# A change to a kernel

A Trainium2 kernel in raw Bass. Each change is traced through the code before it is run; then its result is given, and at the end why.

## The inputs

From the reference program:

~~~python
D_MODEL = 1024
BATCH = 1
SEQ = 512
DEPTH = 2
DEC_BATCH = 1
DEC_SEQ = 32
PAST_LEN = 1024
CHUNK = 64
N_MIXERS = 2
N_SB_LAYERS = (DEPTH + N_MIXERS - 1) // N_MIXERS
N_RW_LAYERS = DEPTH // N_MIXERS
SB_HEADS = 16
SB_HEAD_DIM = D_MODEL // SB_HEADS
Q_BLOCK = 128
RW_HEAD_DIM = 64
RW_HEADS = D_MODEL // RW_HEAD_DIM
RW_DECAY_LORA = max(32, int(round(1.8 * D_MODEL ** 0.5 / 32)) * 32)
RW_AAA_LORA = max(32, int(round(1.8 * D_MODEL ** 0.5 / 32)) * 32)
RW_MV_LORA = max(32, int(round(1.3 * D_MODEL ** 0.5 / 32)) * 32)
RW_GATE_LORA = max(32, int(round(0.6 * D_MODEL ** 0.8 / 32)) * 32)
RW_GN_EPS = 64e-5
N_MEM = 256
XA_HEADS = 4
XA_HEAD_DIM = D_MODEL // XA_HEADS
FFN_HIDDEN = ((8 * D_MODEL // 3 + 255) // 256) * 256
NORM_EPS = 1e-6
kernel_name = 'hybrid_stickbreak_rwkv7_stream'
~~~

The reference program's inputs, by name, type and shape:

~~~text
x_prompt: float32 [1, 512, 1024]
x_sample: float32 [1, 32, 1024]
mem_prompt: float32 [1, 256, 1024]
cache_sb_k: float32 [1, 1, 1024, 16, 64]
cache_sb_v: float32 [1, 1, 1024, 16, 64]
state_rwkv_wkv: float32 [1, 1, 16, 64, 64]
state_rwkv_shift: float32 [1, 1, 1024]
cache_mem_k: float32 [2, 1, 256, 4, 256]
cache_mem_v: float32 [2, 1, 256, 4, 256]
norm_mix: float32 [2, 1024]
norm_xattn: float32 [2, 1024]
norm_ffn: float32 [2, 1024]
norm_mem: float32 [2, 1024]
norm_final: float32 [1024]
sb_w_qkv: float32 [1, 1024, 3072]
sb_w_o: float32 [1, 1024, 1024]
rw_mu: float32 [1, 6, 1024]
rw_w_r: float32 [1, 1024, 1024]
rw_w_k: float32 [1, 1024, 1024]
rw_w_v: float32 [1, 1024, 1024]
rw_w_o: float32 [1, 1024, 1024]
rw_w0: float32 [1, 1024]
rw_w1: float32 [1, 1024, 64]
rw_w2: float32 [1, 64, 1024]
rw_a0: float32 [1, 1024]
rw_a1: float32 [1, 1024, 64]
rw_a2: float32 [1, 64, 1024]
rw_v0: float32 [0, 1024]
rw_v1: float32 [0, 1024, 32]
rw_v2: float32 [0, 32, 1024]
rw_g1: float32 [1, 1024, 160]
rw_g2: float32 [1, 160, 1024]
rw_k_k: float32 [1, 1024]
rw_k_a: float32 [1, 1024]
rw_r_k: float32 [1, 16, 64]
rw_lnx_w: float32 [1, 1024]
rw_lnx_b: float32 [1, 1024]
xa_w_q: float32 [2, 1024, 1024]
xa_w_kv: float32 [2, 1024, 2048]
xa_w_o: float32 [2, 1024, 1024]
ffn_w_gate_up: float32 [2, 1024, 5632]
ffn_w_down: float32 [2, 2816, 1024]
~~~

## The kernel

This version passes the check below. Parts that the changes do not touch are left out, as marked.

~~~python
from contextlib import ExitStack, contextmanager
import numpy as np
import concourse.bass as bass
from concourse import mybir
F32 = mybir.dt.float32
F32R = mybir.dt.float32r
I32 = mybir.dt.int32
BF16 = mybir.dt.bfloat16
ALU = mybir.AluOpType
ACT = mybir.ActivationFunctionType
AX_X = mybir.AxisListType.X
P = 128
D = 1024
KT = D // P
SEQ = 512
DEC = 32
T = SEQ + DEC
HALF = T // 2
PAST = 1024
NMEM = 256
HD = 64
PAIRS = D // P
# ... lines 23 to 47 left out
        self.bank = lambda q: 2 * q
# ... lines 49 to 84 left out
        self.psum = ctx.enter_context(nc.psum_tensor("psum", [P, 8, 512], F32))
# ... lines 86 to 94 left out
        for sem in self.slot_emptied:
# ... lines 96 to 105 left out
    def sem(self, name, primed=False):
        self.stage_sems.append(self.nc.alloc_semaphore(f"{name}_{self.stages}"))
        if primed:
            self.nc.sync.sem_inc(self.stage_sems[-1], PRIMED)
        return self.stage_sems[-1]
# ... lines 111 to 251 left out
class Follow:
    def __init__(self, c, name, x, job, closing, gain=None, high=None, low=None):
        self.c, self.x, self.job, self.closing = c, x, job, closing
        self.gain, self.high_part, self.low_part = gain, high, low
        self.sq = [c.flat(9, T, at=i * T) for i in range(2)]
        self.total, self.inv, self.root = (c.flat(9, T, at=i * T) for i in (3, 4, 5))
# ... lines 258 to 298 left out
class Norm:
    def __init__(self, c, name, x, gain, parts, tokens=T):
# ... lines 301 to 304 left out
        self.inv, self.root = c.flat(9, tokens, at=4 * T), c.flat(9, tokens, at=5 * T)
# ... lines 306 to 348 left out
def project(c, job, nxt, by_vector, by_scalar, beside=None, norm=None, by_pool=None, starts=None):
# ... lines 350 to 356 left out
    with c.stage() as block:
# ... lines 358 to 370 left out
        def _(dve):
            if job.parts:
                split_and_empty(c, dve, job, {u: emptying(dve, e, u) for u, e in by_vector.items()}, beside, norm)
            elif by_vector:
# ... lines 375 to 397 left out
def scaled_to(c, dst, norm, scale=1.0):
    nc = c.nc
    def emit(s):
        def run(it, ps):
            out = dst[:, bass.ds(it * RING + s, 1), :]
            out = halves(out) if dst.shape[-1] == T else out.rearrange("p o t -> p (o t)")
# ... lines 404 to 433 left out
def constants(c, rows, vectors):
    nc = c.nc
    c.ident = c.tile("ident", [P, P])
# ... lines 437 to 443 left out
    with c.stage() as block:
# ... lines 445 to 451 left out
        def _(pool):
            for t, v in ((c.ident, 1.0), (c.ones, 1.0), (c.later, -1.0)):
# ... lines 454 to 456 left out
            sel.keep(pool, c.ident[:], [[-1, P]], ALU.is_equal, 0, 1)
            sel.keep(pool, c.later[:], [[-1, P]], ALU.is_ge, 0, 1)
        @block.vector
        def _(dve):
            dve.wait_ge(sel.done, sel.steps)
            nc.vector.tensor_copy(c.ident_bf[:], c.ident[:]).then_inc(cast, 1)
            nc.vector.tensor_scalar(c.later_r[:], c.later[:], HD ** 0.5, None, ALU.mult).then_inc(cast, 1)
            nc.vector.tensor_scalar(c.neg_ones_r[:], c.ones[:], -HD ** 0.5, None, ALU.mult).then_inc(cast, 1)
            nc.vector.tensor_scalar(c.barred[:], c.later[:], float(2 ** 100), None, ALU.mult).then_inc(cast, 1)
            dve.wait_ge(cast, 4)
def wkv_constants(c):
# ... lines 468 to 475 left out
    def make(pool):
        for t in (c.head_ones, c.near_mask, c.far_mask, c.in8_lo, c.to16_lo, c.to32_lo, c.to64_lo, c.ident64):
            sel.fill(pool, t, 1.0)
        sel.same_block(pool, c.head_ones, HD)
        sel.step(pool, c.nc.gpsimd.tensor_scalar(c.centre[:], c.head_ones[:], -1.0 / HD, None, ALU.mult))
        sel.step(pool, c.nc.gpsimd.tensor_tensor(c.centre[:], c.centre[:], c.ident[:], ALU.add))
# ... lines 482 to 496 left out
class Vectors:
# ... lines 498 to 511 left out
    def load(self, sp, first, end):
        for dst, src in self.loads[first:end]:
            sp.dma_start(dst, src).then_inc(self.landed, 16)
    def turn(self, pe, bank):
        c = self.c
        pe.wait_ge(self.landed, 16 * len(self.loads))
        c.nc.tensor.transpose(c.psum[:, bank, 0:P], self.stack[0], c.ident[:])
        c.nc.tensor.transpose(c.psum[:, bank, P:P + 56], self.stack[1], c.ident[0:56, 0:56]).then_inc(self.turned, 1)
    def copy(self, dve, bank):
        dve.wait_ge(self.turned, 1)
        self.c.nc.vector.tensor_copy(self.c.columns[:], self.c.psum[:, bank, 0:P + 56]).then_inc(self.copied, 1)
class Rows:
# ... lines 524 to 539 left out
    def turn(self, pe, i):
# ... lines 541 to 545 left out
        for j in range(4):
            last = self.c.nc.tensor.transpose(self.bank(i)[:, j * P:j * P + w], self.stage[0:w, m, (k + j) * P:(k + j + 1) * P], self.c.ident[0:w, 0:w])
        last.then_inc(self.turned, 1)
    def copy(self, dve, i):
        m, k = self.fills[i]
        w = self.sources[m].shape[0]
        dve.wait_ge(self.turned, i + 1)
        self.c.nc.vector.tensor_copy(self.x[:, k:k + 4, m * P:m * P + w],
                                     self.bank(i).rearrange("p (j t) -> p j t", j=4)[:, :, 0:w]).then_inc(self.copied, 1)
# ... lines 555 to 573 left out
    def make_diagonals(self, pool):
        pool.wait_ge(self.inverted, 1)
        for m in range(len(self.sources)):
            self.c.nc.gpsimd.tensor_scalar(self.diag[:, m, :], self.c.ident[:], self.inv_rows[:, m:m + 1], None, ALU.mult).then_inc(self.spread, 1)
    def spread_inverse(self, pe):
        c = self.c
        pe.wait_ge(self.spread, len(self.sources))
        for m, src in enumerate(self.sources):
            w = src.shape[0]
            last = c.nc.tensor.matmul(c.psum[:, 6 + m // 4, (m % 4) * P:(m % 4) * P + w], c.ones[0:w, :], self.diag[0:w, m, 0:w],
                                      start=True, stop=True, skip_group_check=True)
        last.then_inc(self.summed, 1)
    def copy_inverse(self, act):
        c = self.c
        act.wait_ge(self.summed, 1)
        c.nc.scalar.copy(self.inv[:, 0:SEQ], c.psum[:, 6, :]).then_inc(self.ready, 1)
        c.nc.scalar.copy(self.inv[:, SEQ:T], c.psum[:, 7, 0:DEC]).then_inc(self.ready, 1)
KEY_TILES = SEQ // P
PAST_TILES = PAST // P
PAIR_WORDS = 2 * DEC
TILE_AT = {1: 0, 3: 384, 2: 512}
NEW_AT = 768
EXP_CAP = 30.0 * HD ** 0.5
UNIT_WORDS = dict(x0=832, x1=768, y0=512, y1=512, s=PAST_TILES * 2 * DEC)
UNIT_BANK = dict(x0=0, y0=2, x1=3, y1=5, s=6)
def project_qkv(c, job, nxt, x_rows, vectors, qkv, k_rows, v_rows, k_new, v_new, by_pool, past_loads, k_stored, v_stored):
# ... lines 600 to 609 left out
    with c.stage() as block:
# ... lines 611 to 621 left out
        def _(pe):
            def turn(f):
                g, i = divmod(f, tiles)
                w = P if i < KEY_TILES else DEC
# ... lines 626 to 628 left out
                for j in range(4):
                    last = nc.tensor.transpose(bank(f)[0:w, j * P:(j + 1) * P], qkv[:, target(4 * g + j), i * P:i * P + w], c.ident[:])
# ... lines 631 to 645 left out
        def _(pool):
            nc.gpsimd.memset(x_rows.total[:, KEY_TILES:], 0.0).then_inc(cleared, 1)
            pool.wait_ge(cleared, 1)
            nc.gpsimd.memset(v_new, 0.0).then_inc(cleared, 1)
# ... lines 650 to 652 left out
        def _(dve):
            for i in range(len(x_rows.fills)):
                x_rows.copy(dve, i)
            vectors.copy(dve, 0)
# ... lines 657 to 670 left out
        def _(act):
# ... lines 672 to 680 left out
            for f in range(groups * tiles):
                g, i = divmod(f, tiles)
                cols = slice((g % 2) * 4 * P, (g % 2 + 1) * 4 * P)
                rows, new = (k_rows, k_new) if g < 2 else (v_rows, v_new)
                act.wait_ge(rows_turned, f + 1)
                if i < KEY_TILES:
                    nc.scalar.copy(rows[:, i, cols], bank(f)).then_inc(rows_copied, 1)
                else:
                    nc.scalar.copy(new[0:DEC, cols], bank(f)[0:DEC, :]).then_inc(rows_copied, 1)
                if f % (2 * tiles) == 2 * tiles - 1:
# ... lines 691 to 693 left out
                    act.dma_start(outs["sample_sb_" + n].rearrange("l b p h d -> (l b p) (h d)"), new[0:DEC, :]).then_inc(stored, 16)
# ... lines 695 to 705 left out
def stick_breaking(c, q, k, v_rows, v_new, past, o, spaces, v_stored, nxt):
# ... lines 707 to 716 left out
                return views if len(views) > 1 else views[0]
        raise AssertionError("no space")
    units = list(UNIT_WORDS)
    es = [{u: part(n) for u, n in UNIT_WORDS.items()} for _ in range(2)]
    sps, lows, highs = {}, {}, {}
    for u in ("x0", "x1", "y0", "y1"):
        sps[u], lows[u] = part(UNIT_WORDS[u], (F32, F32R))
        highs[u] = part(UNIT_WORDS[u], (F32R,))
    sps["s"] = part(UNIT_WORDS["s"])
    r_high, r_low = part(PAIR_WORDS, (F32R,)), part(PAIR_WORDS, (F32R,))
    past_kt = part(PAST)
    q_new = part(PAIRS * PAIR_WORDS).rearrange("p (k n) -> p k n", k=PAIRS)
    strict = part(P, (F32R,))
# ... lines 730 to 739 stand in the diff
            "scores_capped", "exp_taken", "log_taken", "softplus_ready", "softplus_high", "softplus_split", "sums_added", "weights_ready"))
    suffix_added, suffix_taken = c.sem("suffix_added"), c.sem("suffix_taken")
    o_done, o_copied, so_done, so_copied = c.sem("o_done"), c.sem("o_copied"), c.sem("sample_o_done"), c.sem("sample_o_copied")
    with c.stage() as block:
        @block.sync
        def _(sp):
# ... lines 746 to 752 stand in the diff
            sp.wait_ge(v_stored, 2 * 16)
        @block.gpsimd
        def _(pool):
            nc.gpsimd.memset(q_new, 0.0).then_inc(cleared, 1)
            pool.wait_ge(cleared, 1)
            for h, r in enumerate(heads):
                nc.gpsimd.tensor_copy(q_new[r, :, h * DEC:(h + 1) * DEC], q[r, :, SEQ:T]).then_inc(queries_padded, 1)
# ... lines 760 to 774 stand in the diff
                    pe.wait_ge(w_ready["x1"], p)
                for j, a in TILE_AT.items():
                    for h, r in enumerate(heads):
                        mm(zs[f"x{h}"][:, a:a + SEQ - j * P], k[r, p, j * P:(j + 1) * P], q[r, p, j * P:SEQ],
                           start=j != 3, stop=False, skip_group_check=True)
                for h in range(2):
                    for a in TILE_AT.values():
                        last = mm(zs[f"x{h}"][:, a:a + P], c.ident_bf[:], c.barred[:], start=False, stop=False, skip_group_check=True)
                for h in range(2):
                    mm(zs["x0"][:, NEW_AT + h * DEC:NEW_AT + (h + 1) * DEC], c.ident_bf[:], c.barred[:, 0:DEC], start=False, stop=False, skip_group_check=True)
                if p == 0:
                    pe.wait_ge(queries_padded, 2)
                mm(zs["x0"][0:DEC, NEW_AT:], k[:, p, SEQ:T], q_new[:, p, :], start=False, stop=False, skip_group_check=True).then_inc(scored["x"], 1)
            def scores_y(p):
# ... lines 789 to 791 left out
                for h, r in enumerate(heads):
                    mm(zs[f"y{h}"], k[r, p, 0:P], q[r, p, 0:SEQ], start=True, stop=False, skip_group_check=True)
                for h in range(2):
                    last = mm(zs[f"y{h}"][:, 0:P], c.ident_bf[:], c.barred[:], start=False, stop=False, skip_group_check=True)
                last.then_inc(scored["y"], 1)
            def scores_s(p):
                pe.wait_ge(past_kt_lo, p + 1)
                pe.wait_ge(past_kt_hi, p + 1)
                if p:
                    pe.wait_ge(suffix_taken, p)
                for t in range(PAST_TILES):
                    last = mm(zs["s"][:, t * PAIR_WORDS:(t + 1) * PAIR_WORDS], past_kt[:, t * P:(t + 1) * P], q_new[:, p, :],
                              start=t == 0, stop=False, skip_group_check=True)
                last.then_inc(scored["s"], 1)
            def sum_x(p, h):
                u = f"x{h}"
                pe.wait_ge(sp_split[u], p + 1)
                for x in (highs[u], lows[u]):
                    z, end = zs[u], x is lows[u]
                    mm(z[:, 0:512], c.later_r[:], x[:, 0:512], start=False, stop=False, skip_group_check=True)
                    mm(z[:, 512:], c.later_r[:], x[:, 512:], start=False, stop=False, skip_group_check=True)
                    mm(z[:, 128:384], c.neg_ones_r[:], x[:, 512:768], start=False, stop=False, skip_group_check=True)
                    mm(z[:, 256:384], c.neg_ones_r[:], x[:, 384:512], start=False, stop=end, skip_group_check=True)
                    last = mm(z[:, 640:768], c.neg_ones_r[:], x[:, 384:512], start=False, stop=end, skip_group_check=True)
                last.then_inc(summed[u], 1)
            def sum_y(p, h):
                u, v = f"y{h}", f"x{h}"
                pe.wait_ge(sp_split[u], p + 1)
                for x, y in ((highs[v], highs[u]), (lows[v], lows[u])):
                    z = zs[u]
                    mm(z, c.later_r[:], y, start=False, stop=False, skip_group_check=True)
                    mm(z[:, 128:], c.neg_ones_r[:], x[:, 0:384], start=False, stop=False, skip_group_check=True)
                    mm(z[:, 256:], c.neg_ones_r[:], x[:, 512:768], start=False, stop=False, skip_group_check=True)
                    last = mm(z[:, 384:], c.neg_ones_r[:], x[:, 384:512], start=False, stop=y is lows[u], skip_group_check=True)
                last.then_inc(summed[u], 1)
            def sum_s(p):
                if p == 0:
                    pe.wait_ge(strict_made, 1)
                pe.wait_ge(sp_split["s"], p + 1)
                z = zs["s"].rearrange("p (t n) -> p t n", t=PAST_TILES)
                for r, x in ((r_high, highs["x0"]), (r_low, lows["x0"])):
                    mm(z, strict, over_tiles(r), start=False, stop=False, skip_group_check=True)
                    last = mm(z, c.neg_ones_r[:], over_tiles(x[:, NEW_AT:]), start=False, stop=r is r_low, skip_group_check=True)
                last.then_inc(summed["s"], 1)
            def values(p):
                for u in ("x0", "x1", "y0", "y1"):
                    pe.wait_ge(w_ready[u], p + 1)
                for j in range(KEY_TILES):
                    for h, r in enumerate(heads):
                        e = es[p % 2][f"x{h}"][:, TILE_AT[j]:TILE_AT[j] + SEQ - j * P] if j else es[p % 2][f"y{h}"]
                        last = mm(c.psum[r, 7, j * P:SEQ], v_rows[:, j, p * P + h * HD:p * P + (h + 1) * HD], e,
                                  start=j == 0, stop=j == KEY_TILES - 1, skip_group_check=True)
# ... lines 844 to 865 stand in the diff
                sum_x(p, 1)
                sum_y(p, 1)
                if p + 1 < PAIRS:
                    scores_x(p + 1)
                sum_s(p)
# ... lines 871 to 879 stand in the diff
                dve.wait_ge(scored[u[0]], p + 1)
                if p >= 2:
                    dve.wait_ge(so_done, p - 1)
                nc.vector.tensor_scalar(es[p % 2][u], zs[u], EXP_CAP, None, ALU.min).then_inc(capped[u], 1)
            def softplus(u, p):
                dve.wait_ge(log_taken[u], p + 1)
                if p:
                    dve.wait_ge(summed["y" + u[1] if u != "s" else u], p)
                    if u == "x0":
                        dve.wait_ge(summed["s"], p)
                    if u == "s":
                        dve.wait_ge(suffix_taken, p)
                nc.vector.scalar_tensor_tensor(out=sps[u], in0=zs[u], scalar=HD ** -0.5, in1=es[p % 2][u],
                                               op0=ALU.mult, op1=ALU.max).then_inc(sp_ready[u], 1)
            def low_part(u, p):
                dve.wait_ge(sp_high[u], p + 1)
                take_low(c, lows[u], sps[u], highs[u]).then_inc(sp_split[u], 1)
            def suffixes(p):
                for i in range(3):
                    n, d = (PAST_TILES - 2 ** i) * PAIR_WORDS, 2 ** i * PAIR_WORDS
                    if i:
                        dve.wait_ge(suffix_added, 3 * p + i)
                    else:
                        dve.wait_ge(sp_ready["s"], p + 1)
                    nc.vector.tensor_tensor(sps["s"][:, 0:n], sps["s"][:, 0:n], sps["s"][:, d:d + n], ALU.add).then_inc(suffix_added, 1)
                dve.wait_ge(sp_high["s"], p + 1)
                take_low(c, r_low, sps["s"][:, 0:PAIR_WORDS], r_high).then_inc(sp_split["s"], 1)
            def take_suffix(p):
                dve.wait_ge(summed["s"], p + 1)
                nc.vector.scalar_tensor_tensor(out=es[p % 2]["s"], in0=sps["s"], scalar=-HD ** 0.5, in1=zs["s"],
# ... lines 910 to 916 stand in the diff
                split_unit(c, dve, nxt, 0, u)
            for p in range(PAIRS):
                cap("x0", p)
                if p:
                    take_suffix(p - 1)
                cap("x1", p)
                softplus("x0", p)
                cap("y0", p)
# ... lines 925 to 931 stand in the diff
                softplus("y0", p)
                softplus("x1", p)
                cap("y1", p)
                low_part("y0", p)
                low_part("x1", p)
                softplus("y1", p)
                cap("s", p)
                low_part("y1", p)
                softplus("s", p)
                suffixes(p)
            take_suffix(PAIRS - 1)
            copy_sample(PAIRS - 1)
        @block.scalar
        def _(act):
            def exp(u, p):
                act.wait_ge(capped[u], p + 1)
                nc.scalar.activation(es[p % 2][u], es[p % 2][u], ACT.Exp, scale=HD ** -0.5).then_inc(exp_taken[u], 1)
            def log(u, p):
                act.wait_ge(exp_taken[u], p + 1)
                nc.scalar.activation(es[p % 2][u], es[p % 2][u], ACT.Ln, bias=1.0).then_inc(log_taken[u], 1)
# ... lines 952 to 954 left out
            def weights(u, p):
                act.wait_ge(summed[u], p + 1)
                nc.scalar.activation(es[p % 2][u], zs[u], ACT.Exp, scale=HD ** -0.5).then_inc(w_ready[u], 1)
            def weights_s(p):
                act.wait_ge(suffix_taken, p + 1)
                e = es[p % 2]["s"]
                nc.scalar.activation(e, e, ACT.Exp, scale=HD ** -0.5).then_inc(w_ready["s"], 1)
            def copy_out(p):
                act.wait_ge(o_done, p + 1)
                nc.scalar.copy(o[:, p, 0:SEQ], c.psum[:, 7, :]).then_inc(o_copied, 1)
            for p in range(PAIRS):
                exp("x0", p)
                if p:
                    weights_s(p - 1)
                log("x0", p)
                if p:
                    copy_out(p - 1)
                high_part("x0", p)
                exp("y0", p)
# ... lines 974 to 983 stand in the diff
                log("y1", p)
                weights("x0", p)
                high_part("y1", p)
                exp("s", p)
                log("s", p)
                weights("x1", p)
                weights("y0", p)
                weights("y1", p)
                act.wait_ge(suffix_added, 3 * p + 3)
                nc.scalar.activation(r_high, sps["s"][:, 0:PAIR_WORDS], ACT.Copy).then_inc(sp_high["s"], 1)
            weights_s(PAIRS - 1)
            copy_out(PAIRS - 1)
class Memory:
# ... lines 997 to 1040 left out
    def turn(self, pe, g):
# ... lines 1042 to 1045 left out
        for k in (2 * g, 2 * g + 1):
            for m in range(NMEM // P):
                last = c.nc.tensor.transpose(self.tile(k)[:, m * P:(m + 1) * P], self.rows[:, m, k * P:(k + 1) * P], c.ident[:])
# ... lines 1049 to 1058 left out
def mix_and_query(c, name, layer, o, kv, xq, nxt, mem, norm, kv_out, kv_rows, q_out, cached, s_kt, stored, split=None):
# ... lines 1060 to 1065 left out
    with c.stage() as block:
# ... lines 1067 to 1072 left out
        def _(pe):
            def turn_rows(i):
# ... lines 1075 to 1079 left out
                for m in range(MT):
                    for j in range(4):
                        last = nc.tensor.transpose(c.psum[:, 6 + m, j * P:(j + 1) * P], kv_out[:, 4 * i + j, m * P:(m + 1) * P], c.ident[:])
                    last.then_inc(rows_turned, 1)
            def turn_cached(g):
# ... lines 1085 to 1089 left out
                for j in range(2):
                    for m in range(MT):
                        last = nc.tensor.transpose(c.psum[:, 6 + g % 2, (2 * j + m) * P:(2 * j + m + 1) * P],
                                                   cached[0][1][:, m, (2 * g + j) * P:(2 * g + j + 1) * P], c.ident[:])
# ... lines 1094 to 1142 left out
        def _(act):
            def copy_rows(i):
                for m in range(MT):
                    act.wait_ge(rows_turned, MT * i + m + 1)
                    nc.scalar.copy(kv_rows[:, m, 4 * i * P:4 * (i + 1) * P], c.psum[:, 6 + m, :]).then_inc(rows_copied, 1)
# ... lines 1148 to 1160 left out
            for g in range(4):
                act.wait_ge(cached_turned, g + 1)
                nc.scalar.copy(s_kt[:, 2 * g:2 * g + 2, :], c.psum[:, 6 + g % 2, :].rearrange("p (j n) -> p j n", j=2)).then_inc(cached_copied, 1)
            for u in range(kv.per):
                act.wait_ge(*done(c, kv, u))
                nc.scalar.copy(kv_out[:, u, :], psum_of(c, kv, u)).then_inc(c.slot_emptied[kv.slot(u)], 1)
# ... lines 1167 to 1172 left out
def cross_attention(c, name, q, kv, kv_rows, s_kt, s_v, o, scratch, rows_stored, nxt):
# ... lines 1174 to 1176 left out
    QT = SEQ // P
# ... lines 1178 to 1188 left out
    prob, prob_t = [part(QT, NMEM) for _ in range(SETS)], [part(MT, SEQ) for _ in range(SETS)]
# ... lines 1190 to 1193 left out
    lanes = [slice(g * DEC, (g + 1) * DEC) for g in range(XH)]
# ... lines 1195 to 1203 left out
    def sample_tiles(t, e):
        return t[:, e::2, SEQ:T]
    def sample_out(e):
        return c.psum[:, 6, e * P:(e + 1) * P].rearrange("p (g t) -> p g t", g=XH)
    with c.stage() as block:
# ... lines 1209 to 1212 left out
        def _(pe):
            mm, tr = nc.tensor.matmul, nc.tensor.transpose
            def score(g):
                if g >= SETS:
                    pe.wait_ge(o_low, 2 * (g - SETS) + 2)
                for i in range(QT):
                    for kk in range(2):
                        last = mm(scores(g)[:, i, :], q[:, 2 * g + kk, i * P:(i + 1) * P], kv[:, 2 * g + kk, :],
                                  start=kk == 0 and i % 2 == 0, stop=kk == 1, skip_group_check=True)
                    if i % 2:
                        last.then_inc(scored, 1)
            def score_sample():
                for kk in range(2):
                    for g, r in enumerate(lanes):
                        last = mm(c.psum[r, 6, 0:NMEM], q[:, 2 * g + kk, SEQ:T], s_kt[:, 2 * g + kk, :], start=kk == 0, stop=kk == 1,
                                  skip_group_check=True)
                last.then_inc(scored_s, 1)
            def turn(g):
                pe.wait_ge(scaled, QT * (g + 1))
                for m in range(MT):
                    for i in range(QT):
                        last = tr(bank(g, m)[:, i * P:(i + 1) * P], prob[g % SETS][:, i, m * P:(m + 1) * P], c.ident[:])
                    last.then_inc(turned, 1)
            def turn_sample():
                pe.wait_ge(scaled_s, 1)
                for m in range(MT):
                    last = tr(c.psum[:, 6, m * P:(m + 1) * P], prob_s[:, m * P:(m + 1) * P], c.ident[:])
                last.then_inc(turned_s, 1)
            def weigh(g):
                pe.wait_ge(first_copied, g + 1)
                pe.wait_ge(second_copied, g + 1)
                for e in range(2):
                    for m in range(MT):
                        last = mm(bank(g, e), kv_rows[:, m, D + (2 * g + e) * P:D + (2 * g + e + 1) * P], prob_t[g % SETS][:, m, :],
                                  start=m == 0, stop=m == MT - 1)
                    last.then_inc(weighed, 1)
            def weigh_sample():
                pe.wait_ge(copied_s, 1)
                for m in range(MT):
                    for g, r in enumerate(lanes):
                        last = mm(c.psum[r, 7, 0:NMEM], prob_ts[:, m, r], s_v[:, m, 2 * g * P:2 * (g + 1) * P], start=m == 0, stop=m == MT - 1,
                                  skip_group_check=True)
                last.then_inc(weighed_s, 1)
            def turn_out_sample():
                pe.wait_ge(rows_s_copied, 1)
                for e in range(2):
                    last = tr(c.psum[:, 6, e * P:(e + 1) * P], rows_s[:, e * P:(e + 1) * P], c.ident[:])
# ... lines 1260 to 1277 left out
        def _(dve):
# ... lines 1279 to 1298 left out
            def take_out(g, e):
                dve.wait_ge(o_high, 2 * g + e + 1)
                take_low(c, o.low[:, 2 * g + e, 0:SEQ], bank(g, e), o.high[:, 2 * g + e, 0:SEQ]).then_inc(o_low, 1)
# ... lines 1302 to 1328 left out
            for e in range(2):
                dve.wait_ge(o_s_high, 2)
                take_low(c, sample_tiles(o.low, e), sample_out(e), sample_tiles(o.high, e)).then_inc(o_s_low, 1)
# ... lines 1332 to 1335 left out
        def _(act):
# ... lines 1337 to 1344 left out
            def copy_second(g):
                act.wait_ge(turned, MT * g + 2)
                nc.scalar.copy(prob_t[g % SETS][:, 1, :], bank(g, 1)).then_inc(second_copied, 1)
            def take_out(g):
                for e in range(2):
                    act.wait_ge(weighed, 2 * g + e + 1)
                    nc.scalar.activation(o.high[:, 2 * g + e, 0:SEQ], bank(g, e), ACT.Copy).then_inc(o_high, 1)
# ... lines 1352 to 1359 left out
            nc.scalar.copy(prob_ts, c.psum[:, 6, 0:NMEM].rearrange("p (m t) -> p m t", m=MT)).then_inc(copied_s, 1)
# ... lines 1361 to 1365 left out
            for e in range(2):
                nc.scalar.activation(sample_tiles(o.high, e), sample_out(e), ACT.Copy).then_inc(o_s_high, 1)
            copy_second(3)
            take_out(3)
class Finish:
    def __init__(self, c, name, x, down, closing, gain, scaled, rows, last_rows, small, outs):
        self.c, self.x, self.down, self.closing, self.gain = c, x, down, closing, gain
        self.y, self.rows, self.last_rows, self.outs = scaled, rows, last_rows, outs
        self.sq, self.total = [c.flat(9, T, at=i * T) for i in range(2)], c.flat(9, T, at=3 * T)
        self.last_squared = c.sem(name + "_last_squared")
        self.root, self.inv = small[:, 0:8], small[:, 8:16]
        self.groups = [(g * P, P) for g in range(SEQ // P)] + [(SEQ, DEC)]
# ... lines 1378 to 1417 left out
    def turn(self, pe, k):
# ... lines 1419 to 1421 left out
        for g, (t0, n) in enumerate(self.groups):
            last = self.c.nc.tensor.transpose(self.turned_rows(g), self.y[k % 2][:, t0:t0 + n], self.c.ident[:])
        last.then_inc(self.turned, 1)
    def keep(self, act, k):
        act.wait_ge(self.turned, k + 1)
        for g in range(5):
            self.c.nc.scalar.copy(self.kept_rows(g, k, k + 1), self.turned_rows(g)).then_inc(self.copied, 1)
    def sum_total(self, pe):
        pe.wait_ge(self.totalled, KT - 2)
        pe.wait_ge(*out_of(self.c, self.down, *self.closing(KT - 2)))
        for g, (t0, n) in enumerate(self.groups):
            self.c.nc.tensor.matmul(self.c.psum[0:n, 0, 8 * g:8 * g + 8], self.total[:, t0:t0 + n], self.c.ones[:, 0:8], start=g == 0, stop=False,
                                    skip_group_check=True)
    def sum_last(self, pe):
        pe.wait_ge(self.last_squared, 1)
        for g, (t0, n) in enumerate(self.groups):
            last = self.c.nc.tensor.matmul(self.c.psum[0:n, 0, 8 * g:8 * g + 8], self.sq[(KT - 1) % 2][:, t0:t0 + n], self.c.ones[:, 0:8],
                                           start=False, stop=True, skip_group_check=True)
        last.then_inc(self.summed, 1)
    def take_root(self, act):
# ... lines 1442 to 1445 left out
        nc.scalar.activation(self.root[0:DEC, 4:5], sums[0:DEC, 4:5], ACT.Ln, scale=1.0 / D, bias=c.eps[0:DEC, 0:1]).then_inc(self.rooted, 1)
        act.wait_ge(self.rooted, 2)
        nc.scalar.activation(self.inv[:, 0:4], self.root[:, 0:4], ACT.Exp, scale=-0.5).then_inc(self.inverted, 1)
        nc.scalar.activation(self.inv[0:DEC, 4:5], self.root[0:DEC, 4:5], ACT.Exp, scale=-0.5).then_inc(self.inverted, 1)
# ... lines 1450 to 1468 left out
        for sem, count, g in ((self.divided, 2, 0), (halved, 2, 2), (self.divided, 4, 1), (halved, 4, 3), (self.divided, 6, 4)):
# ... lines 1470 to 1472 left out
class LowRank:
    def __init__(self, c, h):
        self.c, self.h = c, h
        self.first = [c.region(8, t=LORA, at=i * KT * LORA) for i in range(2)]
        self.first_g = c.region(8, t=GATE, at=2 * KT * LORA)
        self.mixed = [c.region(8, t=LORA, at=2 * KT * LORA + KT * GATE + i * KT * LORA) for i in range(2)]
        self.lanes = [slice(0, HD), slice(HD, P)]
# ... lines 1480 to 1483 left out
    def scale(self, pool):
        pool.wait_ge(self.landed, 48)
        for lane, m in enumerate((1, 4)):
            mu = self.c.vec["rw_mu"][:, m * KT:(m + 1) * KT].rearrange("p (k o) -> p k o", o=1).broadcast_to([P, KT, LORA])
            self.c.nc.gpsimd.tensor_tensor(self.mixed[lane], self.first[lane], mu, ALU.mult).then_inc(self.scaled, 1)
# ... lines 1489 to 1657 left out
def time_mix(c, r, k, v, h, xx, mix_g, parts, A, B, R, K, V, bonus, gate_low, low_rank):
# ... lines 1659 to 1682 left out
    with c.stage() as block:
# ... lines 1684 to 1695 left out
        def _(pe):
# ... lines 1697 to 1747 left out
            def bonus_sum(p):
                pe.wait_ge(s["rk_ready"], p + 1)
                if p == 0:
                    pe.wait_ge(s["lora_taken"], 4 * PAIRS)
# ... lines 1752 to 1767 left out
        def _(dve):
            nc.vector.tensor_scalar(xx[:, :, 0:1], h[:, :, 0:1], -1.0, None, ALU.mult).then_inc(s["shifted"], 1)
            nc.vector.tensor_tensor(xx[:, :, SEQ:SEQ + 1], c.vec["state_rwkv_shift"].rearrange("p (k o) -> p k o", o=1),
                                    h[:, :, SEQ:SEQ + 1], ALU.subtract).then_inc(s["shifted"], 1)
            nc.vector.tensor_tensor(xx[:, :, SEQ + 1:T], h[:, :, SEQ:T - 1], h[:, :, SEQ + 1:T], ALU.subtract).then_inc(s["shifted"], 1)
            for n in range(KT):
                nc.vector.tensor_tensor(xx[:, n, 1:SEQ], h[:, n, 0:SEQ - 1], h[:, n, 1:SEQ], ALU.subtract).then_inc(s["shifted"], 1)
# ... lines 1775 to 1829 left out
            def decayed(p):
# ... lines 1831 to 1841 left out
                nc.vector.tensor_scalar(A[:, p, 0:SEQ + 1:L], bonus[:, p, 0:SEQ + 1:L], -1.0, None, ALU.mult).then_inc(s["a_done"], 1)
# ... lines 1843 to 1856 left out
        def _(act):
            act.wait_ge(s["shift_turned"], 1)
            nc.scalar.copy(shift_rows, c.psum[0:KT, 7, 0:2 * P].rearrange("p (i n) -> p i n", i=2)).then_inc(s["shift_copied"], 1)
# ... lines 1860 to 1917 left out
            act.wait_ge(s["scanned"], PAIRS)
            act.wait_ge(s["shift_stored"], 32)
            ends = A[:, :, 0:SEQ].rearrange("p k (n l) -> p k n l", l=L)[:, :, :, L - 1]
            nc.scalar.activation(c.chunk_decay[:, :, 0:SEQ // L], ends, ACT.Exp, scale=minus).then_inc(s["ends_taken"], 1)
            nc.scalar.activation(c.chunk_decay[:, :, SEQ // L:], A[:, :, T - 1:T], ACT.Exp, scale=minus).then_inc(s["ends_taken"], 1)
# ... lines 1923 to 1936 left out
        def _(pool):
# ... lines 1938 to 1941 left out
            nc.gpsimd.memset(goes_on[:, 0:SEQ + 1:L], 0.0).then_inc(s["going"], 1)
            for lane in range(RING):
                pool.wait_ge(c.unit_done[lane], c.rounds)
            nc.gpsimd.memset(c.flat(1, 6 * REGION)[:, 5 * REGION:5 * REGION + DEC], 0.0).then_inc(s["cleared"], 1)
# ... lines 1946 to 1959 left out
def wkv(c, spaces, A, B, R, K, V, y, stored):
# ... lines 1961 to 1987 left out
    loaded, first = c.sem("state_turned"), c.sem("state_ready")
    final_turned, final_copied = c.sem("final_turned"), c.sem("final_copied")
    both = list(zip(quads, s))
# ... lines 1991 to 2020 left out
    with c.stage() as block:
# ... lines 2022 to 2028 left out
        def _(pool):
# ... lines 2030 to 2072 left out
            def fade(i):
                for z, e in both:
                    if i == sample:
                        pool.wait_ge(first, 2)
                    pool.wait_ge(e["s_ready"], i)
                    nc.gpsimd.tensor_tensor(z.faded, state(z, i), decay(z, i), ALU.mult).then_inc(e["faded_ready"], 1)
            for i in range(chunks):
# ... lines 2080 to 2091 left out
                else:
# ... lines 2093 to 2095 left out
                    for t, src in ((a_pad, A), (b_pad, B), (k_pad, K)):
                        nc.gpsimd.tensor_copy(t[:, :, 0:DEC], src[:, :, SEQ:T]).then_inc(padded, 1)
        @block.vector
        def _(dve):
# ... lines 2100 to 2144 left out
            for i in range(-1, chunks):
# ... lines 2146 to 2162 left out
                if i == 0:
                    dve.wait_ge(loaded, 1)
                    for q, z in enumerate(quads):
                        nc.vector.tensor_copy(z.state[2], c.psum[:, 3, 4 * q * L:4 * (q + 1) * L].rearrange("p (j n) -> p j n", j=4)).then_inc(first, 1)
            for g in range(2):
                for b in range(2):
                    dve.wait_ge(final_turned, 2 * g + b + 1)
                    nc.vector.tensor_copy(rows_out[g][:, 4 * b:4 * b + 4, :], c.psum[0:HD, 2 * g + b, :].rearrange("p (j n) -> p j n", j=4)).then_inc(final_copied, 1)
        @block.scalar
        def _(act):
            def am(i):
                for q, (z, e) in enumerate(both):
# ... lines 2175 to 2177 left out
                    nc.scalar.copy(by_side(z.am), slot(q, 0)).then_inc(e["am_copied"], 1)
            def b_rows(i):
                for q, (z, e) in enumerate(both):
                    act.wait_ge(e["b_turned"], i + 1)
                    nc.scalar.copy(by_side(z.b_rows), slot(q, 0)).then_inc(e["b_rows_ready"], 1)
            def k_rows(i):
                for q, (z, e) in enumerate(both):
                    act.wait_ge(e["k_turned"], i + 1)
                    nc.scalar.copy(by_side(z.k_rows), slot(q, 0)).then_inc(e["k_rows_ready"], 1)
            def v_rows(i):
                for q, (z, e) in enumerate(both):
                    act.wait_ge(e["v_turned"], i + 1)
                    nc.scalar.copy(by_side(z.v_rows), slot(q, 1)).then_inc(e["v_rows_ready"], 1)
            def m2t(i):
                for q, (z, e) in enumerate(both):
                    act.wait_ge(e["m2t_done"], i + 1)
                    nc.scalar.copy(by_side(z.m2t), slot(q, 0)).then_inc(e["m2t_ready"], 1)
            def x(i):
                for q, (z, e) in enumerate(both):
                    act.wait_ge(e["x_done"], i + 1)
                    nc.scalar.copy(by_side(z.x), slot(q, 0)).then_inc(e["x_ready"], 1)
# ... lines 2199 to 2203 left out
            def w(i):
                for q, (z, e) in enumerate(both):
                    act.wait_ge(e["w_done"], i + 1)
                    nc.scalar.copy(by_side(z.w), slot(q, 0)).then_inc(e["w_ready"], 1)
            def out(i):
                n = DEC if i == sample else L
                for q, (z, e) in enumerate(both):
                    act.wait_ge(e["y_done"], i + 1)
                    nc.scalar.copy(by_pair(tokens(y, z, i, n)), slot(q, 1)[:, :, :, 0:n]).then_inc(e["y_ready"], 1)
# ... lines 2213 to 2231 left out
        def _(pe):
            mm, tr = nc.tensor.matmul, nc.tensor.transpose
# ... lines 2234 to 2296 left out
            def turn_v(i):
                for q, (z, e) in enumerate(both):
                    pe.wait_ge(e["v_in_ready"], i + 1)
                    pe.wait_ge(e["q16_ready"], i + 1)
                    if q == 0 and i == 1:
                        pe.wait_ge(first, 2)
# ... lines 2303 to 2368 left out
            def w(i):
                for q, (z, e) in enumerate(both):
                    if i == sample:
                        pe.wait_ge(first, 2)
# ... lines 2373 to 2465 left out
class GroupNorm:
# ... lines 2467 to 2512 left out
    def invert(self, act, p):
# ... lines 2514 to 2517 left out
        nc.scalar.activation(inv.rearrange("p (a b) -> p a b", a=2), self.c.psum[:, 6:8, 0:HALF], ACT.Ln, scale=1.0 / HD, bias=self.c.eps[:, 1:2]).then_inc(self.logged, 1)
# ... lines 2519 to 2537 left out
def gate_and_query(c, name, layer, o, kv, xq, nxt, gn, mem, norm, kv_out, kv_rows, q_out, cached, s_kt, stored, states_stored):
# ... lines 2539 to 2544 left out
    with c.stage() as block:
# ... lines 2546 to 2555 left out
        def _(pe):
# ... lines 2557 to 2597 left out
            pe.wait_ge(gn.full, PAIRS)
# ... lines 2599 to 2650 left out
        def _(act):
            def keep(j):
                act.wait_ge(*done(c, kv, j))
                nc.scalar.copy(kv_out[:, j, :], psum_of(c, kv, j)).then_inc(c.slot_emptied[kv.slot(j)], 1)
            def copy_rows(i):
                for m in range(MT):
                    act.wait_ge(rows_turned, MT * i + m + 1)
                    nc.scalar.copy(kv_rows[:, m, 4 * i * P:4 * (i + 1) * P], c.psum[:, 6 + m, :]).then_inc(rows_copied, 1)
# ... lines 2659 to 2691 left out
            for g in range(4):
                act.wait_ge(cached_turned, g + 1)
                nc.scalar.copy(s_kt[:, 2 * g:2 * g + 2, :], c.psum[:, 6 + g % 2, :].rearrange("p (j n) -> p j n", j=2)).then_inc(cached_copied, 1)
def build(nc, ins, outs):
    with ExitStack() as ctx:
# ... lines 2697 to 2781 left out
        k_new, v_new = (c.flat(7, D, at=i * D) for i in range(2))
        past = Past(c, *([c.flat(r, PAST, at=at + i * PAST) for i in range(2)] for r, at in ((7, 2 * D), (6, 0))))
# ... lines 2784 to 2828 left out
~~~

## The check

Each version is built for the chip and then run in the instruction-level simulator with its race detector on. The run must end, and the outputs must be finite and agree with the reference within bounds. A version can fail by a data race, a semaphore race, a deadlock, NaN or inf, wrong values, a read of memory that it has not written, or a refusal by the build. The simulator fills memory that was never written with NaN and refuses most reads of bytes that still belong to an earlier tile. The race detector takes semaphore waits and drains, with what follows from them, as order. Queue order serves between TensorE's matmuls and transposes, except in the row-tile case below; on another engine it does not order a compute instruction's write after an earlier compute instruction's read, whatever the distance. It also counts as data races, when nothing orders them, two engines on one PSUM bank and 32-partition quadrant, reads included; two matmuls from different row tiles of one tiling mode into one bank and quadrant; and two Pool instructions in which different Q7 cores both read or both write the same 16 partitions, the cores being counted from each operand's start partition. A wait on an engine's compute instruction covers its earlier compute instructions. Most reads of SBUF or PSUM bytes last written under another tensor's name are refused, padding included.

## Change 1, to the kernel above

~~~diff
--- before.py
+++ after.py
@@ -730,10 +730,11 @@
     flat_psum = c.psum[:].rearrange("p b n -> p (b n)")
     zs = {u: flat_psum[:, UNIT_BANK[u] * 512:UNIT_BANK[u] * 512 + n] for u, n in UNIT_WORDS.items()}
     heads = [slice(0, HD), slice(HD, P)]
+    sample_out = c.psum[:, UNIT_BANK["x1"] + 1, 256:256 + DEC]
     def over_tiles(ap):
         return ap.rearrange("p (o n) -> p o n", o=1).broadcast_to([P, PAST_TILES, PAIR_WORDS])
     cleared, queries_padded, strict_made = c.sem("queries_cleared"), c.sem("queries_padded"), c.sem("strict_made")
-    past_turned, past_kt_lo, past_kt_hi = c.sem("past_turned"), c.sem("past_kt_lo"), c.sem("past_kt_hi")
+    low_turned, high_turned, past_kt_lo, past_kt_hi = (c.sem(x) for x in ("past_low_turned", "past_high_turned", "past_kt_lo", "past_kt_hi"))
     scored = {x: c.sem("scored_" + x) for x in ("x", "y", "s")}
     capped, exp_taken, log_taken, sp_ready, sp_high, sp_split, summed, w_ready = (
         {u: c.sem(f"{x}_{u}") for u in units} for x in (
@@ -746,7 +747,8 @@
             for p in range(2):
                 past.load_v(sp, p)
             for p in range(2, PAIRS):
-                sp.wait_ge(past_turned, 2 * (p - 1))
+                sp.wait_ge(high_turned, p - 1)
+                sp.wait_ge(low_turned, p - 1)
                 past.load_k(sp, p)
                 sp.wait_ge(so_done, p - 1)
                 past.load_v(sp, p)
@@ -760,15 +762,19 @@
         @block.tensor
         def _(pe):
             mm = nc.tensor.matmul
-            def turn_past(p, i):
+            def turn_high_half(p):
                 pe.wait_ge(past.k_landed[p % 2], 16 * (p // 2 + 1))
-                if i:
-                    pe.wait_ge(past_kt_lo, p + 1)
-                elif p:
-                    pe.wait_ge(so_copied, p)
+                if p:
+                    pe.wait_ge(suffix_taken, p)
                 for j in range(4):
-                    last = nc.tensor.transpose(c.psum[:, 7, j * P:(j + 1) * P], past.k[p % 2][:, 4 * i + j, :], c.ident[:])
-                last.then_inc(past_turned, 1)
+                    last = nc.tensor.transpose(zs["s"][:, j * P:(j + 1) * P], past.k[p % 2][:, 4 + j, :], c.ident[:])
+                last.then_inc(high_turned, 1)
+            def turn_low_half(p):
+                if p:
+                    pe.wait_ge(o_copied, p)
+                for j in range(4):
+                    last = nc.tensor.transpose(c.psum[:, 7, j * P:(j + 1) * P], past.k[p % 2][:, j, :], c.ident[:])
+                last.then_inc(low_turned, 1)
             def scores_x(p):
                 if p:
                     pe.wait_ge(w_ready["x0"], p)
@@ -844,22 +850,26 @@
                 last.then_inc(o_done, 1)
             def values_s(p):
                 pe.wait_ge(w_ready["s"], p + 1)
-                pe.wait_ge(o_copied, p + 1)
                 pe.wait_ge(past.v_landed[p % 2], 16 * (p // 2 + 1))
+                if p:
+                    pe.wait_ge(so_copied, p)
+                if p + 1 < PAIRS:
+                    pe.wait_ge(capped["x1"], p + 2)
+                first = p == PAIRS - 1
                 for t in range(PAST_TILES):
                     for h, r in enumerate(heads):
                         a = t * PAIR_WORDS + h * DEC
-                        mm(c.psum[r, 7, 0:DEC], past.v[p % 2][:, t, r], es[p % 2]["s"][:, a:a + DEC], start=t == 0, stop=False, skip_group_check=True)
+                        mm(sample_out[r], past.v[p % 2][:, t, r], es[p % 2]["s"][:, a:a + DEC], start=first and t == 0, stop=False, skip_group_check=True)
                 for h, r in enumerate(heads):
                     a = NEW_AT + h * DEC
-                    last = mm(c.psum[r, 7, 0:DEC], v_new[:, p * P + h * HD:p * P + (h + 1) * HD], es[p % 2]["x0"][:, a:a + DEC],
+                    last = mm(sample_out[r], v_new[:, p * P + h * HD:p * P + (h + 1) * HD], es[p % 2]["x0"][:, a:a + DEC],
                               start=False, stop=True, skip_group_check=True)
                 last.then_inc(so_done, 1)
             scores_x(0)
             scores_y(0)
-            turn_past(0, 0)
+            turn_high_half(0)
+            turn_low_half(0)
             for p in range(PAIRS):
-                turn_past(p, 1)
                 sum_x(p, 0)
                 scores_s(p)
                 sum_y(p, 0)
@@ -871,9 +881,9 @@
                 values(p)
                 if p + 1 < PAIRS:
                     scores_y(p + 1)
+                    turn_high_half(p + 1)
+                    turn_low_half(p + 1)
                 values_s(p)
-                if p + 1 < PAIRS:
-                    turn_past(p + 1, 0)
         @block.vector
         def _(dve):
             def cap(u, p):
@@ -910,7 +920,7 @@
                                                op0=ALU.mult, op1=ALU.add).then_inc(suffix_taken, 1)
             def copy_sample(p):
                 dve.wait_ge(so_done, p + 1)
-                nc.vector.tensor_copy(o[:, p, SEQ:T], c.psum[:, 7, 0:DEC]).then_inc(so_copied, 1)
+                nc.vector.tensor_copy(o[:, p, SEQ:T], sample_out).then_inc(so_copied, 1)
             nc.vector.scalar_tensor_tensor(out=strict, in0=c.ident[:], scalar=HD ** 0.5, in1=c.later_r[:].bitcast(F32),
                                            op0=ALU.mult, op1=ALU.add).then_inc(strict_made, 1)
             for u in range(AHEAD):
@@ -925,7 +935,7 @@
                 if p:
                     copy_sample(p - 1)
                 low_part("x0", p)
-                dve.wait_ge(past_turned, 2 * p + 1)
+                dve.wait_ge(low_turned, p + 1)
                 if p:
                     dve.wait_ge(scored["s"], p)
                 nc.vector.tensor_copy(past_kt[:, 0:512], c.psum[:, 7, :]).then_inc(past_kt_lo, 1)
@@ -974,10 +984,10 @@
                 exp("x1", p)
                 log("y0", p)
                 log("x1", p)
-                act.wait_ge(past_turned, 2 * p + 2)
+                act.wait_ge(high_turned, p + 1)
                 if p:
                     act.wait_ge(scored["s"], p)
-                nc.scalar.copy(past_kt[:, 512:PAST], c.psum[:, 7, :]).then_inc(past_kt_hi, 1)
+                nc.scalar.copy(past_kt[:, 512:PAST], zs["s"]).then_inc(past_kt_hi, 1)
                 high_part("y0", p)
                 high_part("x1", p)
                 exp("y1", p)
~~~

### Trace

1. The hunks in order:
   - New view `sample_out` = bank 4 (`UNIT_BANK["x1"] + 1`), words 256 to 287. `past_turned` is split into `low_turned` and `high_turned`.
   - sync: `load_k(p)` waits for both semaphores at p-1.
   - tensor: `turn_past` becomes `turn_high_half` (into `zs["s"]`, bank 6) and `turn_low_half` (bank 7).
   - tensor: `values_s` writes `sample_out`, with new waits on `so_copied` and `capped["x1"]`. Its `o_copied` wait goes, and `start` is true only in the last pair.
   - tensor: both turns of p+1 now precede `values_s(p)`.
   - vector: `copy_sample` reads bank 4, and the low copy waits for `low_turned`.
   - scalar: the high copy reads `zs["s"]` after `high_turned`.

2. Bank map. x0 has 832 words: bank 0 and words 0 to 319 of bank 1. y0 is bank 2. x1 has 768 words: bank 3 and words 0 to 255 of bank 4. y1 is bank 5, s is bank 6 with 8*64 = 512 words, and the output is bank 7. `sample_out` covers bank 4 words 256 to 287, so no bytes are shared with x1, but the bank is.

3. Does `start=False` in `values_s(0)` accumulate onto old contents? PE order is `scores_x(1)`, `sum_s(0)`, `values(0)`, `scores_y(1)`, the turns of pair 1, then `values_s(0)`. In `scores_x(1)`, j=2 has a=512, width 256 and `start=j != 3`, which is true. It writes 128 partitions of bank 4. The Trainium skill's PSUM page says such a matmul clears the bits of the whole 2 KiB bank in the quadrants written. Words 256 to 287 are therefore clear. At t=0 each head overwrites its 64 partitions, and t=1 to 7 plus the `v_new` matmul add. The same holds for p=3 through `scores_x(4)`. For p=7 there is no `scores_x(8)`; `first` is true, so t=0 starts. Head 0 clears quadrants 0 and 1, head 1 clears 2 and 3, and neither clears the other. The question closes at `start=first and t == 0`.

4. Does `values_s` damage x1's open group? For p<7 it clears nothing and sets bits only at words 256 to 287, while `sum_x(p+1, 1)` adds only at words 0 to 255 of bank 4. For p=7 the clear hits x1's bits after `values(7)` waited for `w_ready["x1"]` at 8, so nothing more is added to x1. No harm there.

5. Bank 4 conflicts while `values_s(p)` writes:
   - DVE `cap("x1", p+1)` reads the bank. `pe.wait_ge(capped["x1"], p + 2)` covers it, since the cap of pair p+1 is increment p+2.
   - DVE `softplus("x1", p+1)` also reads it. On DVE it follows `copy_sample(p)`, whose `dve.wait_ge(so_done, p + 1)` puts it after `values_s(p)`.
   - ACT `weights("x1", p)` was waited for in `values(p)`. ACT `weights("x1", p+1)` needs `summed["x1"]` at p+2, which PE issues later.

6. Bank 4 conflicts while `copy_sample(p-1)` reads. The next PE write there is `sum_x(p, 1)`: `sum_x(p, 0)` uses banks 0 and 1, `scores_s` bank 6, `sum_y(p, 0)` bank 2. `sum_x(p, 1)` waits for `sp_split["x1"]` at p+1, which comes from `low_part("x1", p)`, after `copy_sample(p-1)` on DVE. A wait on that instruction covers the earlier copy. ACT's `weights("x1", p)` waits for that sum, so it is ordered as well. `values_s(p)` has `so_copied` at p besides.

7. Bank 6. `turn_high_half(p+1)` waits for `suffix_taken` at p+1, which is `take_suffix(p)`, the last reader of `zs["s"]` for pair p; `cap("s", p)` and `softplus("s", p)` are earlier on DVE. ACT copies the half after `high_turned` p+2. `scores_s(p+1)` waits for `past_kt_hi` at p+2 before overwriting, and its t=0 start clears the bits the transposes set. DVE reads the bank again only after `scored["s"]`. No two engines meet there. Four transposes of 128 words fill exactly 512.

8. Bank 7. `turn_low_half(p+1)` waits for `o_copied` at p+1, so `copy_out(p)` has read the bank. DVE's low copy waits for `low_turned` p+2. `values(p+1)` writes next; does anything replace the removed `past_kt_lo` wait of `turn_past(p, 1)`? `scores_s(p+1)` waits for `past_kt_lo` at p+2, earlier on PE. The removed `o_copied` in `values_s` is no longer needed, since that function has left bank 7.

9. `past_kt` writes are still held by `scored["s"]` at p on both engines. For `load_k(2)`, counts of 1 on both semaphores mean both halves of pair 0 were read; for `load_k(7)`, counts of 6 cover pairs 0 to 5, buffer 1's previous user among them. `load_v(p)` keeps `so_done` p-1. The `es` reuse in `cap(u, p)` keeps `so_done` p-1 as well.

10. Is there a wait cycle? Trip p=0 on PE: after `scores_y(1)`, `turn_high_half(1)` needs `take_suffix(0)`. DVE reaches it after `cap("x0", 1)`, whose scores are issued, and `sum_s(0)` is issued. `turn_low_half(1)` needs `copy_out(0)`; ACT reaches it after `exp("x0", 1)`, `weights_s(0)` and `log("x0", 1)`, none needing `values_s(0)`. `values_s(0)` then needs `capped["x1"]` 2, and DVE does that cap before it stops at `copy_sample(0)`. Middle trip p=3: `cap("x1", 4)` needs `so_done` 3, that is `values_s(2)`, already issued. `k` of pair 4 loads after `so_done` 2, which is `values_s(1)`. Last trip p=7: no turns and no capped wait; `so_copied` 7 is `copy_sample(6)`, in DVE trip 7 before `low_part("x0", 7)`, and `weights_s(7)` runs after `take_suffix(7)`. The chain runs forward.

11. First touches and operands. Pair 0 turns into banks 6 and 7 with no wait on older users, and `scores_x(0)` shows banks 0, 1, 3 and 4 entered likewise. The stage helper's boundary is left out, so that ordering cannot be checked in print. `sample_out` is [128, 32]; both heads write 64 partitions each before `copy_sample` reads all. TensorE writes fp32 to PSUM, while DVE and ACT read it, all legal. K is 128 in `values_s`, so the row tiles of `scores_x` form another tiling mode; its two heads keep separate banks (0/1 and 3/4).

12. Forecast: no fault stands. The riskiest new access is `values_s` writing bank 4 beside x1. It should be held by `pe.wait_ge(capped["x1"], p + 2)` together with DVE's order of `copy_sample` before `softplus("x1", ...)`, and its sums by the start of j=2 in `scores_x(p+1)`. What remains is doubt about unprinted lines.

Verdict before the run: it passes the check (chance of passing: 88 in 100).

### Result

The version passed the check. It also gave the right result on a Trainium2 chip.

## Why change 1 passed

A near version failed with a data race:

~~~text
PsumBankConflict: PSUM bank conflict (core 0): PE WRITE(psum) and the earlier DVE READ(psum) both use PSUM bank 4, partitions 0-31, and nothing orders them: the earlier instruction is DVE instruction #122 and engine PE is only synchronized with DVE instructions through #121.
[cut]
~~~

From that version to this one:

~~~diff
--- before.py
+++ after.py
@@ -854,4 +854,6 @@
                 if p:
                     pe.wait_ge(so_copied, p)
+                if p + 1 < PAIRS:
+                    pe.wait_ge(capped["x1"], p + 2)
                 first = p == PAIRS - 1
                 for t in range(PAST_TILES):
~~~

The riskiest access is `values_s(p)` writing `sample_out`, words 256 to 287 of bank 4. Words 0 to 255 of that bank belong to x1, which DVE reads in `cap("x1", p+1)`. The checker and the Trainium skill's PSUM page both count by bank and quadrant, so disjoint words do not help.

In the near version the DVE order reached by PE ends at `take_suffix(p)`. For p<7 the `suffix_taken` wait in `turn_high_half(p+1)` reaches it directly, and `pe.wait_ge(w_ready["s"], p + 1)` reaches it again through `weights_s(p)`. The next DVE instruction is `cap("x1", p+1)`. The message, with PE synchronized through #121 and the conflicting read at #122, fits that neighbouring pair; the pair is likely, since no names are given. `pe.wait_ge(capped["x1"], p + 2)` puts the cap before the write.

The later reader, `softplus("x1", p+1)`, follows `copy_sample(p)` on DVE, and that waits for `so_done`. `weights("x1", p)` on ACT is covered by the waits in `values(p)`. The next PE write, `sum_x(p+1, 1)`, waits for `sp_split["x1"]`, raised after `copy_sample(p)`.

The sums hold too. `scores_x(p+1)` clears bank 4's bits through j=2 with `start` true, and the last pair starts with `first and t == 0`.

The trace in hindsight. The forecast was right. Step 5 decided it, naming the `capped["x1"]` wait that the near version lacks; step 6 closed the reverse direction and step 3 the accumulation bits. Step 11 left open how banks 6 and 7 are handed over from earlier stages, because the stage helper is not printed; the passing run settles that for the simulator, and the chip run gave the right result. The wait order traced in step 10 is borne out by the run ending.

To carry over. When an output moves into unused words of a PSUM bank that another unit still uses, check every other engine's access to that bank and quadrant, and find which exact instruction each wait reaches; also check which start matmul last cleared the bank's bits.
